# A change to a kernel

A Trainium2 kernel in raw Bass. Each change is traced through the code before it is run; then its result is given, and at the end why.

## The inputs

From the reference program:

~~~python
D_MODEL = 2048
BATCH = 1
SEQ = 256
DEPTH = 1
CHUNK = 64
EPS = 1e-6
S5_GROUPS = 32
S5_GROUP_DIM = 16
S5_WIDTH = S5_GROUPS * S5_GROUP_DIM
S5_STATE = 64
S5_DT_MIN = 1e-3
S5_DT_MAX = 1e-1
HG_HEADS = 6
HG_DK = 128
HG_DV = 128
HG_KEY_WIDTH = HG_HEADS * HG_DK
HG_WIDTH = HG_HEADS * HG_DV
ML_HEADS = 4
ML_DH = 192
ML_WIDTH = ML_HEADS * ML_DH
ML_CONV = 4
MIX_WIDTH = S5_WIDTH + HG_WIDTH + ML_WIDTH
N_BRANCH = 3
FFN_DIM = 5632
FFN_CONV = 3
IN_WIDTHS = (S5_WIDTH,
             HG_KEY_WIDTH, HG_KEY_WIDTH,
             HG_WIDTH, HG_WIDTH,
             ML_WIDTH, ML_WIDTH, ML_WIDTH,
             ML_HEADS, ML_HEADS,
             N_BRANCH * D_MODEL)
IN_TOTAL = 12040
_first_inputs = first_inputs
_narrow_inputs = first_inputs
MLA_HEADS = 8
Q_LORA = 512
KV_LORA = 512
QK_NOPE = 128
QK_ROPE = 64
V_DIM = 128
ROPE_THETA = 10000.0
Q_BLOCK = 128
DIL_HEADS = 8
DIL_DIM = 128
DIL_PATTERNS = ((128, 1), (512, 4), (2048, 16))
DIL_BLOCK = 64
N_BRANCH_2 = 2
def setup_inputs(seed=0):
    out = dict(first_inputs(seed))
    for name, value in second_inputs(seed + 1).items():
        if name != "x":
            out[name + "_2"] = value
    return out
def setup_inputs(seed=0):
    import zlib
    import numpy as np
    out = dict(_drawn_inputs(seed))
    spreads = {}
    factors = {'g_mix_2': 8.0,
     'b_gate_2': 8.0,
     'g_cq_2': 8.0,
     'w_uq_2': 8.0,
     'g_ckv_2': 8.0,
     'w_ukv_2': 6.286,
     'g_q_nope_2': 8.0,
     'g_q_rope_2': 8.0,
     'g_k_nope_2': 8.0,
     'g_k_rope_2': 8.0,
     'g_q_dil_2': 64.0,
     'g_k_dil_2': 64.0,
     'w_o_mla_2': 6.285,
     'g_ffn_2': 29.765}
    for name, (base, spread) in spreads.items():
        noise = np.random.default_rng([zlib.crc32(name.encode()), seed]).standard_normal(out[name].shape)
        drawn = base * np.exp(spread * noise) if base else spread * noise
        out[name] = __import__('jax').numpy.asarray(drawn.astype(out[name].dtype))
    for name, factor in factors.items():
        out[name] = (out[name] * factor).astype(out[name].dtype)
    return out
~~~

## The kernel

This version passes the check below. Parts that the changes do not touch are left out, as marked.

~~~python
from contextlib import ExitStack
import numpy as np
import concourse.bass as bass
from concourse import mybir
F32 = mybir.dt.float32
R32 = mybir.dt.float32r
I32 = mybir.dt.int32
ALU = mybir.AluOpType
ACT = mybir.ActivationFunctionType
AX = mybir.AxisListType
P = 128
T = 256
TB = T // P
D = 2048
KT = D // P
EPS = 1e-6
RING = 4
# ... lines 18 to 34 left out
HEADS = 8
# ... lines 36 to 55 left out
M_TILES = 34
# ... lines 57 to 79 left out
    def add(self, n=1):
        self.k += n
    def value(self):
        if self.i is None or self.per == 0:
            return self.base + self.k
        return self.i * self.per + (self.base + self.k)
    def enter(self, i, per):
        self.base, self.k, self.i, self.per = self.base + self.k, 0, i, per
    def leave(self, rounds):
        assert self.k == self.per, (self.k, self.per)
        self.base, self.k, self.i, self.per = self.base + self.per * rounds, 0, None, 0
class Units:
    def __init__(self, landed, rounded, lowered, consumed, drained):
        self.pos = 0
        self.landed, self.rounded, self.lowered, self.consumed, self.drained = (
            [Count(s) for s in sems] for sems in (landed, rounded, lowered, consumed, drained))
    def next(self, drained=True, split=False):
        s = self.pos % RING
        self.pos += 1
        self.landed[s].add(16)
        before, free = self.consumed[s].value(), self.drained[s].value()
        self.consumed[s].add()
        if split:
            self.rounded[s].add()
            self.lowered[s].add()
        if drained:
            self.drained[s].add()
        return s, self.landed[s].value(), before, self.consumed[s].value(), free
    def enter(self, i, turns=1, drained=1, split=0):
        self.turns = turns
        for counts, per in ((self.landed, 16), (self.rounded, split), (self.lowered, split),
                            (self.consumed, 1), (self.drained, drained)):
            for c in counts:
                c.enter(i, per * turns)
    def leave(self, n):
        self.pos += (n - 1) * self.turns * RING
        for c in self.landed + self.rounded + self.lowered + self.consumed + self.drained:
            c.leave(n)
    def skip(self, n, drained=True, split=False):
        for _ in range(n):
            self.next(drained, split)
    def align(self, slot):
        while self.pos % RING != slot:
            self.pos += 1
    def token_flags(self, odd):
        return [(q < 2) == odd for q in range(RING)]
    def token_banks(self, odd):
        return [(self.pos + q) % RING for q, kept in enumerate(self.token_flags(odd)) if kept]
    def skip_tokens(self, groups, first=False):
        for g in range(groups):
            for kept in self.token_flags((g % 2 == 1) != first):
                self.next(kept, True)
    def all_drained(self):
        return [(c.sem, c.value()) for c in self.drained]
def build(nc, t, out):
    with ExitStack() as ctx:
        def sb(name, shape, dt=F32):
            return ctx.enter_context(nc.sbuf_tensor(name, shape, dt))
        def alias(name, base, shape, at=0, more=0):
            return nc.alloc_sbuf_tensor_at(name, shape, R32, offset=base + at * T * 4 + more)
        ring = sb("ring", [P, RING, UNIT])
        ring_base = nc.sbuf_base - RING * UNIT * 4
        xT = sb("xT", [P, KT, T])
        hT = sb("hT", [P, KT, T])
        hT_base = nc.sbuf_base - KT * T * 4
        vec = sb("vec", [P, VCOLS])
        cst = sb("cst", [P, 3, P])
        sb("pick_gap", [P, 3 * (2 * HEADS - 1)])
        w_if = sb("w_if", [P, KT, 32 + ML])
        ones = sb("ones", [P, P])
        acol = sb("acol", [P, TB, ML])
        lb = sb("lb", [P, 4, HG])
        s5c = sb("s5c", [P, 16, S5_STATES])
        s5p = sb("s5p", [P, S5_STEPS, 2, S5_STATES])
        rows_r = nc.alloc_sbuf_tensor_at("rows_r", [P, T], R32, offset=nc.sbuf_base - S5_STEPS * 2 * S5_STATES * 4)
        small = sb("small", [P, 2, 8])
        xms = sb("xms", [P, T])
        xrs = sb("xrs", [P, T])
        xtmp = sb("xtmp", [P, T])
        sb("arena_pad", [P, -nc.sbuf_base % 128 // 4])
        ARENA = (nc.sbuf_bytes_remaining - PICKS * 4 - 64) // 4 // 16 * 16
        arena = sb("arena", [P, ARENA])
        arena_base = nc.sbuf_base - ARENA * 4
        pick = sb("pick", [P, PICKS])
        row_sign, row_where = pick[:, 3 * ROW_PICK:3 * ROW_PICK + 1], pick[:, 3 * ROW_PICK + 1:]
        row_sel = ctx.enter_context(nc.sbuf_tensor("row_sel", [P, HEADS], R32))
        def tiles(at, n):
            assert at + n * T <= ARENA, (at + n * T, ARENA)
# ... lines 168 to 174 stand in the diff
        in2_late = alias("in2_late", arena_base, [P, KT - LATE, 2, T], 0)
        in2 = [part[:, k] for part, n in ((in2_early, 8), (in2_mid, 3), (in2_next, 1), (in2_late, KT - LATE))
               for k in range(n)]
        in2_high, in2_low = [x[:, 0] for x in in2], [x[:, 1] for x in in2]
        out_both = alias("out_both", arena_base, [P, 2, KT, T], 46)
        out_high, out_low = out_both[:, 0], out_both[:, 1]
        y_high, y_low = alias("y_high", arena_base, [P, 12, T], 4), alias("y_low", arena_base, [P, M_TILES, T], 0)
        u_high = alias("u_high", arena_base, [P, S5_TILES, T], 127)
        h_high, h_low = alias("h_high", arena_base, [P, KT, T], 46), alias("h_low", hT_base, [P, KT, T])
        half_raw = ring[:, 0:2].rearrange("p s (q c) -> p (s q) c", c=HALF)
        half_low = alias("half_low", ring_base, [P, RING, HALF])
        half_high = alias("half_high", ring_base, [P, RING, HALF], 2 * UNIT // T)
        y2_all, y2_band = alias("y2_all", arena_base, [P, HEADS, T], 0), alias("y2_band", arena_base, [P, HEADS, T], 26)
        y2_low = alias("y2_low", arena_base, [P, 26, T], 0)
        up_early, up_late = alias("up_early", hT_base, [P, 8, 2, T]), alias("up_late", arena_base, [P, 8, 2, T], 78)
        ups = [part[:, k] for part in (up_early, up_late) for k in range(8)]
        acts_both = alias("acts_both", arena_base, [P, 2, FF_TILES, T], 0)
        acts_low, acts_high = acts_both[:, 0], acts_both[:, 1]
        MT = tiles(0, M_TILES)
        VN = arena[:, 34 * T:46 * T].rearrange("p (b h c) -> p b h c", b=TB, c=P)
        W = 94 * T
        CONV, CA, QH, KH = tiles(78 * T, 6), MT[:, CX0:CX0 + 6], tiles(W + 6 * T, 6), tiles(W + 12 * T, 6)
        rows = arena[0:ML, W + 18 * T:W + 24 * T].rearrange("p (k t) -> p k t", t=T)
        MB, TH = tiles(W + 24 * T, 4), tiles(W + 28 * T, 4)
        PM = arena[:, W:W + 6 * T].rearrange("p (h c) -> p h c", h=ML)
        HH, MSQ = CA, QH
        HK, HPR, HX1 = tiles(W, 6), tiles(W + 6 * T, 6), tiles(W + 12 * T, 6)
        HX0, HF, HQ = MT[:, CX0:CX0 + 6], MT[:, F0:F0 + 6], MT[:, Q0:Q0 + 6]
        PD = tiles(W + 18 * T, 6)
        PO = arena[:, W + 24 * T:W + 27 * T].rearrange("p (h c) -> p h c", h=HG)
        hmask = arena[:, W + 33 * T:W + 37 * T].bitcast(I32).rearrange("p (l c) -> p l c", l=8)
        HO, HSQ = HX1, HX0
        SR, SI = tiles(W, 4), tiles(W + 4 * T, 4)
        turns = [(tiles(82 * T, 4), tiles(86 * T, 4))] + [(tiles(W + 16 * T, 4), tiles(W + 20 * T, 4))] * 3
        tmp_r, tmp_i = tiles(W + 24 * T, 4), tiles(W + 28 * T, 4)
        GA = tiles(W + 33 * T, 4)
        s5_b, s5_c = arena[:, 12 * T:16 * T], arena[:, W + 12 * T:W + 16 * T]
        c_re, c_im, c_new, c_tmp = (arena[:, a * T:(a + 2) * T].rearrange("p (n c) -> p n c", c=S5_ROWS)
                                    for a in (106, 108, 102, 104))
        powers = arena[:, 90 * T:94 * T].rearrange("p (j n a) -> p j n a", j=4, a=S5_SIDE)
        ACTS = tiles(0, FF_TILES)
        cv = tiles(127 * T, 4)
        sum2, square2 = arena[:, 129 * T:130 * T], arena[:, 130 * T:131 * T]
        final_rs, mix2_rs = arena[:, 42 * T:43 * T], arena[:, 43 * T:44 * T]
        in2_rs = arena[:, 44 * T:45 * T]
        P2 = tiles(8 * T, 26)
        VD = arena[:, 34 * T:42 * T].rearrange("p (b h c) -> p b h c", b=TB, c=P)
        G2 = tiles(46 * T, GATES2)
        out_sum = tiles(62 * T, KT)
        QN, QR, KN = tiles(0, 8), tiles(127 * T, 4), tiles(78 * T, 8)
        VM = arena[:, 86 * T:94 * T].rearrange("p (b h c) -> p b h c", b=TB, c=P)
        SQE, MSE, RSE = tiles(78 * T, 8), tiles(86 * T, 1), tiles(87 * T, 1)
        SQ, MS, RS = tiles(94 * T, 8), tiles(102 * T, 8), tiles(110 * T, 8)
        band = tiles(118 * T, 6)
        CQ, CKV, KR = P2[:, 0:4], P2[:, 4:8], P2[:, 8:10]
        QD, KD = P2[:, 10:18], P2[:, 18:26]
        OA = P2[:, 0:8]
        sel_pairs = alias("sel_pairs", arena_base, [P, HEADS // 2, P], 110)
        ES = [SQ[:, 0:2], SQ[:, 2:4]]
        PS = [SQ[:, 4:6], SQ[:, 6:8]]
        BS = [RS[:, 4:6], RS[:, 6:8]]
        bank = [ctx.enter_context(nc.psum_tensor(f"bank{i}", [P, 2, T], F32)) for i in range(4)]
        late = ctx.enter_context(nc.psum_tensor("late", [P, 4, 2, T], F32))
        bank += [late[:, i] for i in range(4)]
        bank_row = [b[:].rearrange("p a t -> p (a t)") for b in bank]
        def sem(name):
            return ctx.enter_context(nc.semaphore(name))
        landed = [sem(f"unit_landed{s}") for s in range(RING)]
        rounded = [sem(f"unit_rounded{s}") for s in range(RING)]
        lowered = [sem(f"unit_lowered{s}") for s in range(RING)]
        consumed = [sem(f"unit_consumed{s}") for s in range(RING)]
        drained = [sem(f"bank_drained{s}") for s in range(RING)]
        x_landed = [sem(f"x_landed{g}") for g in range(4)]
        gain_landed, vec_landed, cst_landed = sem("mix_norm_landed"), sem("vec_landed"), sem("cst_landed")
        start_rounded, start_lowered = sem("start_rounded"), sem("start_lowered")
        start_squared, start_summed = sem("start_squared"), sem("start_squares_summed")
        factor_turned, mix_done, h_normed = sem("token_factor_turned"), sem("mix_function_done"), sem("h_normalised")
        hmask_landed, band_landed, x_stored = sem("hmask_landed"), sem("band_landed"), sem("x_stored")
        ones_set = sem("ones_set")
        dve_chain, act_chain = sem("dve_chain"), sem("act_chain")
# ... lines 255 to 313 left out
        squares = [xrs, xtmp]
        X_NORM = dict(src=xT, ms=xms, rs=xrs, groups=[None], n=D)
# ... lines 316 to 444 left out
        def _(pe):
# ... lines 446 to 462 left out
            def unit_split(body, bank_used=True):
                s, _, _, _, free = units.next(split=True)
                pe.wait_ge(lowered[s], units.lowered[s].value())
                if bank_used and (not isinstance(free, int) or free > 0):
                    pe.wait_ge(drained[s], free)
                body(s).then_inc(consumed[s], 1)
# ... lines 469 to 474 left out
            def rounds_split(n, body):
                with pe.Fori(0, n) as i:
                    units.enter(i, split=1)
                    for j in range(RING):
                        unit_split(body)
                units.leave(n)
            def mm3(o, s, c, high, low, first, last):
                c = slice(c * P, (c + 1) * P)
                mm(o, w_high[:, s, c], high, first, False)
                mm(o, w_high[:, s, c], low, False, False)
                return mm(o, w_low[:, s, c], high, False, last)
            def each(x):
                return [x[:, k] for k in range(KT)]
            def project_pairs(pairs, waits=None):
                def body(s):
                    for k in range(KT):
                        if waits:
                            waits(k)
                        c = slice(k * P, (k + 1) * P)
                        mm(bank[s][:], w_high[:, s, c], pairs[k], k == 0, False)
                        last = mm(bank[s][:, 0], w_low[:, s, c], pairs[k][:, 0], False, k == KT - 1)
                    return last
                return body
            def project_split(high, low, waits=None, at=0):
                def body(s):
                    for k in range(KT):
                        if waits:
                            waits(k)
                        last = mm3(bank[at + s][:, 0], s, k, high[k], low[k], k == 0, k == KT - 1)
                    return last
                return body
            merges = [0]
            def merged_out(both):
# ... lines 508 to 512 left out
                unit_split(project_pairs(pairs, waits))
                for j in range(3):
                    unit_split(project_pairs(pairs))
                rounds_split(3, project_pairs(pairs))
# ... lines 517 to 520 left out
            def tokens(odd, high, low):
# ... lines 522 to 524 left out
                for q, kept in enumerate(units.token_flags(odd)):
                    s, _, _, _, _ = units.next(kept, True)
                    pe.wait_ge(lowered[s], units.lowered[s].value())
                    for b in range(TB):
                        o, tok = bank_row[banks[b]], slice(b * P, (b + 1) * P)
                        for j in range(4):
                            k, c = 4 * q + j, slice(512 * j, 512 * (j + 1))
                            mm(o, high[k][:, tok], w_high[:, s, c], k == 0, False)
                            mm(o, high[k][:, tok], w_low[:, s, c], False, False)
                            last = mm(o, low[k][:, tok], w_high[:, s, c], False, k == KT - 1)
# ... lines 535 to 539 left out
            def raw_unit(project, second=False):
# ... lines 541 to 544 left out
                unit_split(project(waits))
# ... lines 546 to 552 left out
                    pe.wait_ge(raw_summed2, KT - 1)
                    mm(bank[5][:, 0], ones[:], sum2).then_inc(norm_summed, 1)
                    norm[0] += 1
            other_sums = [0]
            def sum_squares():
                n = NORMS[norm[0]]
                norm[0] += 1
                other_sums[0] += 1
                pe.wait_ge(norm_squared, other_sums[0])
                if "rows" in n:
                    heads, pieces = len(n["groups"]), len(n["groups"][0])
                    for k in range(pieces):
                        for h in range(heads):
                            one, sq = n["groups"][h][k]
                            q = 32 * (h % 4)
                            last = mm(bank[4][q:q + 32, 0], one, sq, k == 0 and h < 4,
                                      k == pieces - 1 and h >= heads - 4)
                    last.then_inc(norm_summed, 1)
                    return
                for g, parts in enumerate(n["groups"]):
                    for k, (one, sq) in enumerate(parts):
                        last = mm(bank[4 + g // 2][:, g % 2], one, sq, k == 0, k == len(parts) - 1)
                last.then_inc(norm_summed, 1)
            casts = [0]
            def spread_rows():
                rows_ = NORMS[norm[0] - 1]["rows"]
                casts[0] += 1
                pe.wait_ge(norm_rows, casts[0])
                pe.wait_ge(sel_made, 1)
                for h in range(rows_):
                    last = mm(bank[4 + h // 2][:, h % 2], row_sel[:, h:h + 1].broadcast_to([P, P]), rows_r[:])
                last.then_inc(norm_spread, 1)
            def spread_pairs():
                casts[0] += 1
                pe.wait_ge(norm_rows, casts[0])
                for g in range(HEADS // 2):
                    last = mm(bank[4 + g // 2][:, g % 2], sel_pairs[:, g], rows_r[:])
                last.then_inc(norm_spread, 1)
            def rows_back():
                pe.wait_ge(norm_done, norm[0])
            def banks_back():
                pe.wait_ge(norm_mean, norm[0])
            def turn_factor(factor):
                for b in range(TB):
                    c = slice(b * ML, (b + 1) * ML)
                    last = mm(bank[RING + 1][:, 1, c], factor[0:ML, b * P:(b + 1) * P], ident[0:ML, 0:ML])
                last.then_inc(factor_turned, 1)
            def down(m):
                pe.wait_ge(acts_lowered, SPLIT_UP * (m + 1))
                with pe.Fori(0, 8) as i:
                    units.enter(i, turns=2, drained=0, split=1)
                    for c in down_free:
                        c.enter(i, 1)
                    for b in range(2):
                        pe.wait_ge(down_drained[b], down_free[b].value())
                        down_free[b].add()
                        for q in range(4):
                            s, _, _, _, _ = units.next(False, split=True)
                            pe.wait_ge(lowered[s], units.lowered[s].value())
                            for k in range(DOWN):
                                n = q * DOWN + k
                                if n == SPLIT_UP:
                                    pe.wait_ge(last_acts_lowered, 2 * m + 1)
                                if n == FF_TILES - 2:
                                    pe.wait_ge(last_acts_lowered, 2 * m + 2)
                                c = slice(k * P, (k + 1) * P)
                                mm(bank[4 + b][:], w_high[:, s, c], acts_both[:, :, n], n == 0, False)
                                last = mm(bank[4 + b][:, 1], w_low[:, s, c], acts_high[:, n], False, n == FF_TILES - 1)
                            last.then_inc(consumed[s], 1)
                units.leave(8)
                for c in down_free:
                    c.leave(8)
            mix_highs, mix_lows = each(mix_high), each(mix_low)
            unit_split(project_split(mix_highs, mix_lows, lambda k: pe.wait_ge(start_lowered, k + 1), at=RING))
            for j in range(1, RING):
                unit_split(project_split(mix_highs, mix_lows, at=RING))
                if j == 2:
                    norm[0] += 1
                    pe.wait_ge(ones_set, 1)
                    pe.wait_ge(start_summed, 1)
# ... lines 633 to 648 stand in the diff
            last.then_inc(if_summed, 1)
            halves = Units(half_landed, half_rounded, half_lowered, half_consumed, drained)
            halves.drained = units.drained
            def take_half():
                s, there, _, _, _ = halves.next(False)
                pe.wait_ge(half_landed[s], there)
                return s
            def gate():
                at = (halves.pos + 1) % RING
                free = halves.drained[at].value()
                if free > 0:
                    pe.wait_ge(drained[at], free)
                for half in range(2):
                    s, _, _, _, _ = halves.next(half == 1, True)
                    pe.wait_ge(half_rounded[s], halves.rounded[s].value())
                    for j in range(KT // 2):
                        k, c = KT // 2 * half + j, slice(j * P, (j + 1) * P)
                        mm(bank[at][:, 0], half_high[:, s, c], h_high[:, k], k == 0, False)
                        mm(bank[at][:, 0], half_high[:, s, c], h_low[:, k], False, False)
                    pe.wait_ge(half_lowered[s], halves.lowered[s].value())
                    for j in range(KT // 2):
                        k, c = KT // 2 * half + j, slice(j * P, (j + 1) * P)
                        last = mm(bank[at][:, 0], half_low[:, s, c], h_high[:, k], False, k == KT - 1)
                    last.then_inc(half_consumed[s], 1)
            pe.wait_ge(conv_act, 1)
            for part in range(2):
                if part:
                    pe.wait_ge(qk_ready, 1)
                for h in range(ML):
                    if h % 2 == 0:
                        s = take_half()
                    for o, q0, q1, e in PIECES[h]:
                        for n, (k, _, _, _) in enumerate(PIECES[h]):
                            c = (2 * (h % 2) + n) * ML_DH + e
                            last = mm(bank[4 + o // 2][q0:q1, o % 2], half_raw[:, s, c:c + q1 - q0], CA[:, k],
                                      n == 0, n == 1)
                    if h % 2:
                        last.then_inc(half_consumed[s], 1)
            pe.wait_ge(h_lowered, RING)
            gate()
            pe.wait_ge(rows_ready, 1)
            pe.wait_ge(qk_ready, 2)
            for b in range(TB):
                mm(bank[4][:, 0, b * ML:(b + 1) * ML], rows[:, 2, b * P:(b + 1) * P], ident[0:ML, 0:ML])
            for h in range(ML):
                last = mm(bank[5 + h // 2][:, h % 2], spread(h, ML), rows[:, 3])
            last.then_inc(cast_done, 1)
            gate()
            pe.wait_ge(rows_thr, 1)
            pe.wait_ge(cast_taken, 1)
            for h in range(ML):
                last = mm(bank[5 + h // 2][:, h % 2], spread(h, ML), rows[:, 5])
            last.then_inc(cast_done, 1)
            gate()
            pe.wait_ge(cast_taken, 2)
            for h in range(ML):
                for b in range(TB):
                    for n, (k, p0, p1, _) in enumerate(PIECES[h]):
                        last = mm(bank[4 + h][:, b, b * P:T], KH[p0:p1, k, b * P:(b + 1) * P],
                                  QH[p0:p1, k, b * P:T], n == 0, n == 1)
                last.then_inc(ml_scored, 1)
            gate()
            pe.wait_ge(ml_p, ML)
            for h in range(ML):
                mm(bank[4 + h // 2][:, h % 2], ones[:], PM[:, h, 0:T], True, False)
                last = mm(bank[4 + h // 2][:, h % 2, P:T], ones[:], PM[:, h, T:T + P], False, True)
            last.then_inc(ml_den, 1)
            gate()
            pe.wait_ge(ml_den_taken, 1)
            vals = VN[:, :, 6:12].rearrange("p b h c -> p b (h c)")
            for h in range(ML):
                for k, p0, p1, e in PIECES[h]:
                    c = h * ML_DH + e
                    mm(bank[4 + k // 2][p0:p1, k % 2], vals[:, 0, c:c + p1 - p0], PM[:, h, 0:T], True, False)
                    last = mm(bank[4 + k // 2][p0:p1, k % 2, P:T], vals[:, 1, c:c + p1 - p0],
                              PM[:, h, T:T + P], False, True)
            last.then_inc(ml_num, 1)
            gate()
            sum_squares()
            gate()
# ... lines 729 to 759 left out
            def s5_feed(f):
                if f:
                    pe.wait_ge(s5_in, f)
                for part in range(2):
                    c = (4 * (f // 2) + 2 * part + f % 2) * P
                    for n in range(4):
                        r = slice(S5_ROWS * n, S5_ROWS * (n + 1))
                        last = mm(bank[4 + n][:, part], s5_b[r, c:c + P], MT[r, U0 + f])
# ... lines 768 to 830 left out
            for j in range(2):
                unit_split(branches)
            rounds_split(3, branches)
            merged_out(out_both)
            raw_unit(lambda waits: project_pairs(ups, waits))
            for j in range(3):
                unit_split(project_pairs(ups))
            rounds_split(21, project_pairs(ups))
            down(0)
            raw_unit(lambda waits: project_pairs(in2, waits), second=True)
            unit_split(project_pairs(in2))
            rounds_split(2, project_pairs(in2))
# ... lines 843 to 845 left out
            rounds_split(4, project_pairs(in2))
            for g in range(GATES2):
                unit_split(project_pairs(in2))
# ... lines 849 to 970 left out
            for j in range(3):
                unit_split(branches2)
            rounds_split(3, branches2)
            merged_out(out_both)
            raw_unit(lambda waits: project_pairs(ups, waits))
            for j in range(3):
                unit_split(project_pairs(ups))
            rounds_split(21, project_pairs(ups))
            down(1)
        @block.scalar
        def _(act):
# ... lines 982 to 985 left out
            def link(ins):
                ins.then_inc(act_chain, 1)
                chain.add()
                act.wait_ge(act_chain, chain.value())
# ... lines 990 to 1027 left out
            def round_merged(n, high, whole):
                s, _, _, _, free = units.next()
                act.wait_ge(drained[s], free + 1)
                A(high[:, n], whole[:, n], ACT.Copy).then_inc(merged_rounded, 1)
            def merge(high, whole, split):
                if not split:
                    ahead.skip(units.pos + KT - ahead.pos, False)
                for n in range(KT):
                    if split or n >= KT - AHEAD:
                        round_weights(UNIT)
                    if n:
                        round_merged(n - 1, high, whole)
                round_merged(KT - 1, high, whole)
# ... lines 1041 to 1045 left out
            def round_raw(gain):
                norm[0] += 1
                def high(n):
# ... lines 1049 to 1051 left out
                for n in range(KT):
                    round_weights(UNIT)
                    if n:
                        high(n - 1)
                        square_raw(n - 1)
                high(KT - 1)
                square_raw(KT - 1)
                raws[0] += 1
            def round_down_raw():
                def high(n):
                    A(in2_high[n], xT[:, n], ACT.Copy, scale=s5c[:, 0, n:n + 1]).then_inc(raw_rounded, 1)
                act.wait_ge(gains_made, 1)
                for n in range(KT):
                    for q in range(4):
                        s, _, _, there, _ = units.next(False)
                        round_weights(DOWN * P if 4 * n + q + AHEAD < 4 * KT else UNIT)
                        if n == KT - 1 and q == 0:
                            act.wait_ge(consumed[s], there)
                            for k in range(LATE, KT - 1):
                                high(k)
                    act.wait_ge(down_drained[n % 2], 1 + n // 2 + 1)
                    if n < LATE or n == KT - 1:
                        high(n)
# ... lines 1075 to 1086 left out
            def root(at=None):
# ... lines 1088 to 1090 left out
                if "rows" in n:
                    m, r = xms[:], xrs[:]
                else:
                    m, r = ((n[k][:] if n[k] in (xms, xrs) else n[k]) for k in ("ms", "rs"))
# ... lines 1095 to 1099 left out
            for g in range(4):
                act.wait_ge(x_landed[g], 16)
                for k in range(4 * g, 4 * g + 4):
                    A(mix_high[:, k], xT[:, k], ACT.Copy, scale=v("mix_norm", k)).then_inc(start_rounded, 1)
# ... lines 1104 to 1133 left out
            def apply(n, function):
                s, _, _, _, free = units.next()
                act.wait_ge(drained[s], free + 1)
                A(MT[:, n], MT[:, n], function).then_inc(mix_done, 1)
# ... lines 1138 to 1233 left out
            for m, at in enumerate((Q0, O0)):
                A(y_high[:, 6 * m:6 * m + 6], MT[:, at:at + 6], ACT.Copy).then_inc(y_rounded, 1)
# ... lines 1236 to 1247 left out
            for f in range(S5_TILES):
                last = A(MT[:, U0 + f], bank[4 + f // 2][:, f % 2], ACT.Sigmoid, bias=v("b_glu", f))
# ... lines 1250 to 1252 left out
            A(u_high[:], MT[:, U0:U0 + S5_TILES], ACT.Copy).then_inc(y_rounded, 1)
# ... lines 1254 to 1393 left out
            def keep(i):
                h = HEAD_ORDER[i]
                act.wait_ge(at_out, i + 1)
                high, whole = (y2_all, OA) if h < HEADS else (y2_band, QD)
                A(high[:, h % HEADS], bank[OUTPUT][:, 0], ACT.Copy).then_inc(y2_rounded, 1)
# ... lines 1399 to 1425 left out
        def _(dve):
# ... lines 1427 to 1431 left out
            def link(ins):
                ins.then_inc(dve_chain, 1)
                chain.add()
                dve.wait_ge(dve_chain, chain.value())
            def stt(o, a, s, b, op0=M, op1=M, **kw):
                return V.scalar_tensor_tensor(out=o, in0=a, scalar=s, in1=b, op0=op0, op1=op1, **kw)
            def tt(o, a, b, op=M):
                return V.tensor_tensor(o, a, b, op)
# ... lines 1440 to 1445 left out
            def reciprocal_root():
# ... lines 1447 to 1459 left out
                refine(ms, rs, xtmp[:] if one else n["sq"][:, 0:G_])
# ... lines 1461 to 1468 left out
            def rows_out():
                rs, tmp = xrs[:], xtmp[:]
# ... lines 1471 to 1495 left out
            for k in range(KT):
                dve.wait_ge(start_rounded, k + 1)
                stt(mix_low[:, k], xT[:, k], v("mix_norm", k), mix_high[:, k].bitcast(F32), M, SUB)\
# ... lines 1499 to 1513 left out
            refine(xms[:], xrs[:], xtmp[:])
            V.tensor_copy(xtmp[:, 0:1], xrs[:, 0:1]).then_inc(norm_done, 1)
# ... lines 1516 to 1525 left out
                link(stt(o, k, -PI_LO, o, M, ADD))
                link(V.tensor_scalar(o, o, shift, PI_IN, ADD, MIN))
                return V.tensor_scalar(o, o, -PI_IN, None, MAX)
            def unit_modulus(re, im):
                link(tt(den, re, re))
                link(tt(t1, im, im))
                link(tt(den, den, t1, ADD))
                link(V.tensor_scalar(den, den, -0.5, 1.5, M, ADD))
                link(tt(re, re, den))
                link(tt(im, im, den))
            def s5_angles():
                dve.wait_ge(s5_fn, 1)
                link(tt(e_, lr, dt_))
                link(tt(th, li, dt_))
                reduced(r1, kk, 0.0)
            def s5_angles_shifted():
                reduced(r2, kc, float(np.pi / 2)).then_inc(s5_arg, 1)
                c = VAT["hg_lb"]
                tt(lb[:, 0], vec[:, c:c + HG], vec[:, c:c + HG], SUB).then_inc(lb_arg, 1)
            def hg_bounds():
                dve.wait_ge(lb_exp, 1)
                link(V.reciprocal(lb[:, 2], lb[:, 1]))
                link(tt(lb[:, 2], lb[:, 2], lb[:, 1]))
                link(tt(lb[:, 0], lb[:, 2], lb[:, 2], SUB))
                link(V.tensor_scalar(lb[:, 1], lb[:, 0], -1.0, 1.0, M, ADD))
            def s5_first_power():
                dve.wait_ge(s5_fn, 2)
                link(tt(zr, mag, cs))
                link(tt(zi, mag, sn))
                link(V.tensor_copy(s5p[:, 0, 0], cs))
                link(V.tensor_copy(s5p[:, 0, 1], sn))
                unit_modulus(s5p[:, 0, 0], s5p[:, 0, 1])
            def s5_power(k):
                a, b = s5p[:, k - 1], s5p[:, k]
                link(tt(t1, a[:, 1], a[:, 1]))
                link(tt(b[:, 0], a[:, 0], a[:, 0]))
                link(tt(b[:, 0], b[:, 0], t1, SUB))
                link(stt(b[:, 1], a[:, 0], 2.0, a[:, 1]))
                unit_modulus(b[:, 0], b[:, 1])
            def s5_table(j, k):
                tmp = xtmp[:].rearrange("p (n a) -> p n a", a=S5_SIDE)
                if k == 0:
                    link(V.memset(powers[:, 2 * j, :, 0:1], 1.0))
                    link(V.memset(powers[:, 2 * j + 1, :, 0:1], 0.0))
                d = 1 << k
                re, im = powers[:, 2 * j, :, 0:d], powers[:, 2 * j + 1, :, 0:d]
                to_re, to_im = powers[:, 2 * j, :, d:2 * d], powers[:, 2 * j + 1, :, d:2 * d]
                cw, sw = (s5p[:, 4 * j + k, c].rearrange("p (n o) -> p n o", o=1)
                          .broadcast_to([P, S5_STATES, d]) for c in range(2))
                link(tt(to_re, re, cw))
                link(tt(tmp[:, :, 0:d], im, sw))
                link(tt(to_re, to_re, tmp[:, :, 0:d], SUB))
                link(tt(to_im, re, sw))
                link(tt(tmp[:, :, 0:d], im, cw))
                link(tt(to_im, to_im, tmp[:, :, 0:d], ADD))
            def s5_input_factors():
                link(tt(den, lr, lr))
                link(tt(t1, li, li))
                link(tt(den, den, t1, ADD))
                link(V.reciprocal(den, den))
                link(V.tensor_scalar(am1, zr, -1.0, None, ADD))
                link(tt(cr, am1, lr))
                link(tt(t1, zi, li))
                link(tt(cr, cr, t1, ADD))
                link(tt(cr, cr, den))
                link(tt(ci, zi, lr))
                link(tt(t1, am1, li))
                link(tt(ci, ci, t1, SUB))
                link(tt(ci, ci, den))
                link(V.tensor_scalar(nci, ci, -1.0, None, M))
            def ml_conv(k):
                x, o = MT[:, CX0 + k], CONV[:, k]
                w = [v("ml_conv", 5 * k + j) for j in range(5)]
                link(V.tensor_scalar(o, x, w[3], w[4], M, ADD))
                for j in range(1, 4):
                    last = stt(o[:, j:], x[:, 0:T - j], w[3 - j], o[:, j:], M, ADD)
                    if k < ML_TILES - 1 or j < 3:
                        link(last)
                return last
            def empty(u):
# ... lines 1606 to 1612 stand in the diff
                    lower_weights(UNIT)
                if u < 10 or u >= 22:
                    empty(u)
                if u == 9:
                    drained_all()
                    units.skip_tokens(3)
                if u == 2:
                    dve.wait_ge(vec_landed, 16)
                    s5_angles()
                if u == 3:
                    s5_angles_shifted()
                if u == 10:
                    hg_bounds()
                if u == 11:
                    s5_first_power()
                if 12 <= u < 20:
                    s5_power(u - 11) if u - 11 < S5_STEPS else s5_input_factors()
                if 20 <= u < 20 + ML_TILES:
                    last = ml_conv(u - 20)
                    if u == 19 + ML_TILES:
                        last.then_inc(conv_ready, 1)
                if 20 + ML_TILES <= u < 28 + ML_TILES:
                    s5_table((u - 20 - ML_TILES) // 4, (u - 20 - ML_TILES) % 4)
                if u >= MIX - KT:
                    k = u - (MIX - KT)
                    stt(hT[:, k], xT[:, k], v("mix_norm", k), xrs[:]).then_inc(h_normed, 1)
            drained_all()
            dve.wait_ge(mix_done, 24)
            half_units = Units(half_landed, half_rounded, half_lowered, half_consumed, drained)
            half_units.skip(4, False)
            def lower_gate():
                for half in range(2):
                    s, _, _, _, _ = half_units.next(False, split=True)
                    dve.wait_ge(half_rounded[s], half_units.rounded[s].value())
                    tt(half_low[:, s], half_raw[:, s], half_high[:, s].bitcast(F32), SUB).then_inc(half_lowered[s], 1)
            dve.wait_ge(if_summed, 1)
            link(V.tensor_scalar(rows[:, 2], bank[7][0:ML, 0], v("b_ig", 0, ML), None, ADD))
            link(V.tensor_scalar(rows[:, 3], bank[7][32:32 + ML, 0], v("b_fg", 0, ML), None, ADD))
            stt(rows[:, 0], rows[:, 3], -1.0, rows[:, 3], M, MAX).then_inc(rows_abs, 1)
            link(V.tensor_scalar(rows[:, 3], rows[:, 3], 0.0, None, MIN))
            for q in range(RING):
                k = slice(4 * q, 4 * q + 4)
                dve.wait_ge(h_rounded, q + 1)
                tt(h_low[:, k], hT[:, k], h_high[:, k].bitcast(F32), SUB).then_inc(h_lowered, 1)
            dve.wait_ge(rows_log, 1)
            link(tt(rows[:, 3], rows[:, 3], rows[:, 0], SUB))
            link(V.memset(rows[:, 4], 1.0))
            link(V.tensor_tensor_scan(rows[:, 1], rows[:, 4], rows[:, 3], 0.0, M, ADD))
            link(tt(rows[:, 2], rows[:, 2], rows[:, 1], SUB))
            link(V.tensor_tensor_scan(rows[:, 3], rows[:, 2], rows[:, 2], 0.0, MAX, MAX))
            tt(rows[:, 4], rows[:, 1], rows[:, 3], ADD).then_inc(rows_ready, 1)
            lower_gate()
            lower_gate()
            dve.wait_ge(qk_ready, 2)
            dve.wait_ge(cast_taken, 1)
            for h in range(ML):
                V.tensor_scalar(PM[:, h, 0:T], MB[:, h], acol[:, 0, h:h + 1], 0.0, SUB, MAX)
                V.tensor_scalar(PM[:, h, T:], MB[:, h, P:], acol[:, 1, h:h + 1], 0.0, SUB, MAX).then_inc(ml_arg, 1)
            lower_gate()
            def s5_turn(f, part):
                four = slice(4 * f, 4 * f + 4)
                size = [P, 4, S5_SIDE, S5_SIDE]
                lo_c, lo_s = (powers[:, j, four].rearrange("p n (o a) -> p n o a", o=1).broadcast_to(size)
                              for j in (0, 1))
                hi_c, hi_s = (powers[:, j, four].rearrange("p n (a o) -> p n a o", o=1).broadcast_to(size)
                              for j in (2, 3))
                c4, s4, t4 = (x.rearrange("p n (a b) -> p n a b", b=S5_SIDE) for x in (*turns[f], tiles((4 if f else 74) * T, 4)))
                if part == 0:
                    link(tt(c4, hi_c, lo_c))
                    link(tt(t4, hi_s, lo_s))
                    link(tt(c4, c4, t4, SUB))
                else:
                    link(tt(s4, hi_c, lo_s))
                    link(tt(t4, hi_s, lo_c))
                    link(tt(s4, s4, t4, ADD))
            s5_turn(0, 0)
            s5_turn(0, 1)
            lower_gate()
            dve.wait_ge(cst_landed, 48)
            for h in range(ML):
# ... lines 1693 to 1747 left out
            tt(MT[:, O0:O0 + 6], HH, MT[:, O0:O0 + 6]).then_inc(norm_done, 1)
# ... lines 1749 to 1776 left out
            tt(HQ, HO, MT[:, OG0:OG0 + 6]).then_inc(norm_done, 1)
# ... lines 1778 to 1790 left out
            def s5_kept(f):
                dve.wait_ge(s5_out, f + 1)
                link(stt(GA[:, f], MT[:, U0 + f], v("s5_d", f), bank[0][:, 0], M, ADD))
# ... lines 1794 to 1836 left out
            for m, at in enumerate((Q0, O0)):
                dve.wait_ge(y_rounded, m + 1)
                tt(y_low[:, at:at + 6], MT[:, at:at + 6], y_high[:, 6 * m:6 * m + 6].bitcast(F32), SUB)\
# ... lines 1840 to 1844 left out
            tt(MT[:, U0:U0 + 4], MT[:, U0:U0 + 4], GA).then_inc(s5_done, 1)
            lower_weights(UNIT)
            dve.wait_ge(y_rounded, 3)
            tt(y_low[:, U0:U0 + S5_TILES], MT[:, U0:U0 + S5_TILES], u_high[:].bitcast(F32), SUB).then_inc(y_lowered, 1)
            merges = [0]
            def merge(pair, third, high, low, split):
# ... lines 1851 to 1854 left out
                def lower_merged(n):
                    dve.wait_ge(merged_rounded, KT * base + n + 1)
                    tt(low[:, n], out_sum[:, n], high[:, n].bitcast(F32), SUB).then_inc(merged_lowered, 1)
# ... lines 1858 to 1882 left out
            def lower_raw(n, high, low, gain):
                dve.wait_ge(raw_rounded, KT * raws[0] + n + 1)
                stt(low, xT[:, n], gain, high.bitcast(F32), M, SUB).then_inc(raw_lowered, 1)
# ... lines 1886 to 1892 left out
            def residual_raw(gain):
                def low(n):
                    lower_raw(n, ups[n][:, 0], ups[n][:, 1], v(gain, n))
                for n in range(KT):
                    s, _, _, there, free = units.next()
                    lower_weights(UNIT)
                    if n > 1:
                        low(n - 2)
                        sum_raw(n - 2)
                    if n == KT - 1:
                        low(n - 1)
# ... lines 1904 to 1909 left out
                low(KT - 1)
                sum_raw(KT - 1)
                raws[0] += 1
            def raw_root():
                rs = reciprocal_root()
                V.tensor_copy(xtmp[:, 0:1], rs[:, 0:1]).then_inc(norm_done, 1)
# ... lines 1916 to 1922 left out
            def down_raw():
                def low(n):
                    lower_raw(n, in2_high[n], in2_low[n], s5c[:, 0, n:n + 1])
                for n in range(KT):
                    b = n % 2
                    for q in range(4):
                        s, _, _, there, _ = units.next(False)
                        lower_weights(DOWN * P if 4 * n + q + AHEAD < 4 * KT else UNIT)
                        if n == KT - 1 and q == 1:
                            for k in range(LATE, KT - 1):
                                low(k)
# ... lines 1934 to 1936 left out
                    if n < LATE or n == KT - 1:
                        low(n)
# ... lines 1939 to 1974 left out
            def convolved(n, half, o, s):
                def w(c):
                    return vec[:, bass.ds(n * 4 + (VAT["ffn_conv"] + c), 1)]
                x = xtmp[:]
# ... lines 1979 to 1982 left out
                link(tt(x, x, xrs[:]))
# ... lines 1984 to 1994 left out
            def scaled(n, half, o, s):
# ... lines 1996 to 1999 left out
                made_half(tt(o, o, xrs[:]), half)
# ... lines 2001 to 2050 left out
            refine(xms[:], xrs[:], xtmp[:], to=final_rs)
            V.tensor_copy(xtmp[:, 0:1], final_rs[:, 0:1]).then_inc(norm_done, 1)
# ... lines 2053 to 2062 left out
            refine(xms[:], xrs[:], xtmp[:], to=mix2_rs)
            link(tt(in2_rs, final_rs, mix2_rs))
            V.tensor_copy(xtmp[:, 0:1], in2_rs[:, 0:1]).then_inc(norm_done, 1)
# ... lines 2066 to 2109 left out
            def pair_factored(o, s):
                tt(o, bank[s][:, 0], in2_rs)
                tt(xtmp[:], bank[s][:, 1], in2_rs).then_inc(drained[s], 1)
                dve.wait_ge(drained[s], units.drained[s].value())
                return tt(o, o, xtmp[:], ADD)
# ... lines 2115 to 2176 left out
            def lower_output(i):
# ... lines 2178 to 2180 left out
                y, low, high = ((OA[:, h], y2_low[:, 8 + h], y2_all[:, h]) if h < HEADS else
                                (QD[:, h - HEADS], y2_low[:, 10 + h], y2_band[:, h - HEADS]))
                tt(low, y, high.bitcast(F32), SUB).then_inc(y2_lowered, 1)
# ... lines 2184 to 2231 left out
        def _(pool):
            acts = Count(acts_rounded)
            def lower(low, whole, high):
                return nc.gpsimd.tensor_tensor(low, whole, high.bitcast(F32), ALU.subtract)
# ... lines 2236 to 2386 left out
~~~

## The check

Each version is built for the chip and then run in the instruction-level simulator with its race detector on. The run must end, and the outputs must be finite and agree with the reference within bounds. A version can fail by a data race, a semaphore race, a deadlock, NaN or inf, wrong values, a read of memory that it has not written, or a refusal by the build. The simulator fills memory that was never written with NaN and refuses most reads of bytes that still belong to an earlier tile.

## Change 1, to the kernel above

~~~diff
--- before.py
+++ after.py
@@ -168,7 +168,8 @@
             return arena[:, at:at + n * T].rearrange("p (k t) -> p k t", t=T)
         w_low = alias("w_low", ring_base, [P, RING, UNIT])
         w_high = alias("w_high", arena_base, [P, RING, UNIT], 94, W_SHIFT)
-        mix_high, mix_low = (alias(f"mix_{n}", arena_base, [P, KT, T], a) for n, a in (("high", 46), ("low", 62)))
+        mix_both = alias("mix_both", arena_base, [P, 2, KT, T], 46)
+        mix_high, mix_low = mix_both[:, 0], mix_both[:, 1]
         in2_early = alias("in2_early", hT_base, [P, 8, 2, T])
         in2_mid = alias("in2_mid", arena_base, [P, 3, 2, T], 88)
         in2_next = alias("in2_next", arena_base, [P, 1, 2, T], 127)
@@ -633,16 +634,17 @@
                     for k in range(4):
                         last = mm(bank[RING][:, 1], ones[:], hT[:, k], k == 0, k == 3)
                     last.then_inc(norm_summed, 1)
+            mix_pairs = [mix_both[:, :, k] for k in range(KT)]
             for j in range(RING):
-                unit_split(project_split(mix_highs, mix_lows), bank_used=False)
-            unit_split(project_split(mix_highs, mix_lows))
+                unit_split(project_pairs(mix_pairs), bank_used=False)
+            unit_split(project_pairs(mix_pairs))
             pe.wait_ge(cst_landed, 48)
             pe.wait_ge(norm_done, 1)
             turn_factor(xrs)
-            unit_split(project_split(mix_highs, mix_lows))
+            unit_split(project_pairs(mix_pairs))
             for g in range(3):
                 tokens(g % 2 == 1, mix_highs, mix_lows)
-            rounds_split(6, project_split(mix_highs, mix_lows))
+            rounds_split(6, project_pairs(mix_pairs))
             pe.wait_ge(h_normed, KT)
             for k in range(KT):
                 last = mm(bank[7][0:32 + ML, 0], w_if[:, k], hT[:, k], k == 0, k == KT - 1)
@@ -1606,7 +1608,13 @@
                 s, _, _, there, _ = units.next()
                 dve.wait_ge(consumed[s], there)
                 n = u if u < 10 else u - 12
-                tt(MT[:, n], bank[s + RING if u < RING else s][:, 0], xrs[:]).then_inc(drained[s], 1)
+                if u < RING:
+                    tt(MT[:, n], bank[s + RING][:, 0], xrs[:]).then_inc(drained[s], 1)
+                    return
+                tt(MT[:, n], bank[s][:, 0], xrs[:])
+                tt(xtmp[:], bank[s][:, 1], xrs[:]).then_inc(drained[s], 1)
+                dve.wait_ge(drained[s], units.drained[s].value())
+                link(tt(MT[:, n], MT[:, n], xtmp[:], ADD))
             MIX = 46
             for u in range(MIX):
                 while ahead.pos < min(MIX, max(u + AHEAD + 1, u // 2 + 6)):
~~~

### Trace

1. The diff, hunk by hunk.
 - Hunk 1: `mix_high` and `mix_low` become the halves of one alias `mix_both`, [P, 2, KT, T] at tile 46 of the arena.
 - Hunk 2 (PE): units 4 to 7, unit 8, unit 9 and the six rounds after the token groups go from `project_split` to `project_pairs(mix_pairs)`. They now write both halves of `bank[s]`. Units 0 to 3 (`at=RING`) and the tokens stay.
 - Hunk 3 (DVE, `empty`): for u < 4 there is one multiply, as before. For u >= 4 there are two multiplies, into `MT[:, n]` and `xtmp`, with `drained[s]` raised by the second. A wait on `drained[s]` and a linked add into `MT[:, n]` follow.

2. Hunk 1, addresses. Half 0 starts at tile 46. Half 1 starts KT = 16 tiles later, at 62. Those are the old bases, and the end is tile 78 both times. The writers `A(mix_high[:, k], ...)` and `stt(mix_low[:, k], ...)` fill the same bytes under views of the same tensor. Nothing moves, and R32 is kept by `alias`.

3. Hunk 2, operand shapes. `mix_both[:, :, k]` is [P, 2, T] with a step of 16 * 256 elements between halves, so 512 moving columns. The output `bank[s][:]` is [P, 2, T] fp32, 2048 bytes, exactly one bank. This stays within the one-bank limit of the Trainium skill's PSUM page. Partitions come from dim 0 alone. `pairs[k][:, 0]` is the high part, [P, T].

4. Hunk 2, sums. Half 0 receives w_high*high + w_low*high, and half 1 receives w_high*low. Their sum is the same three products as `mm3`. At k == 0 the first matmul covers the full bank with first = True, which clears and overwrites both halves. The w_low matmul then adds in half 0. Half 1 gets its later adds from the first matmul of each k. The values are right provided both halves are added.

5. Hunk 2, bank reuse. Units 0 to 3 use banks 4 to 7, units 4 to 7 use banks 0 to 3. Does `bank_used=False` still hold with half 1 written? No printed matmul before unit 4 touches banks 0 to 3; the square sums go to `bank[RING][:, 1]`, bank 4. Unit 8 is on slot 0, and `free` is the count after units 0 and 4, so 2. `drained[0]` reaches 2 when the second multiply of u = 4 finishes, which is the last reader of bank 0. The bank is safe against the next matmul. `turn_factor` writes bank 5 half 1 after unit 8, and u = 1's read of bank 5 precedes u = 4's increment in the DVE queue.

6. Hunk 2, waits. Each new unit keeps `lowered[s]`, and there is no per-k wait. Units 4 onward need all of mix_low, which unit 0 has already waited for through `start_lowered` up to k + 1 = 16. That closes the input side.

7. Hunk 3, DVE alone. For u = 4: s = 0, `units.next()` makes `drained[0]` 2, n = 4. The first multiply writes MT 4, the second writes `xtmp` and raises `drained[0]` to 2, then the wait for 2. The vector queue is strict FIFO, so the multiply into MT 4 is ahead of the one that signals. The add reads both after the wait, and `link` holds the queue until the add is done. The next `empty` therefore cannot overwrite `xtmp` too early.

8. `xtmp` beside its other users. `s5_table` uses it as `tmp` at u = 26 to 33, after `empty(u)` has ended in a link, and itself ends every step in a link. The refine before the loop and `tensor_copy(xtmp[:, 0:1], ...)` are DVE work that comes earlier. Use of `xtmp` by another engine during this phase would be in lines left out, so it stays open.

9. Who else takes `drained[s]` as a signal? Besides PE, the scalar engine does, in `apply`:
 `s, _, _, _, free = units.next()`, `act.wait_ge(drained[s], free + 1)`, `A(MT[:, n], MT[:, n], function).then_inc(mix_done, 1)`.
 Before the change, `drained[s]` came from the instruction that finished `MT[:, n]`, so the wait covered the data. Now it comes from the multiply into `xtmp`, and `tt(MT[:, n], MT[:, n], xtmp[:], ADD)` follows it.

10. Is `apply` used on units with u >= 4? DVE waits for `mix_done` 24 after the loop, so 24 tiles get a function. MIX is 46, of which 12 are token units, leaving 34 tiles. Only tiles 0 to 3 come from u < RING. At least 20 of the 24 applied tiles are thus emptied by the new path. The call list itself is left out, but this count does not depend on it.

11. A middle trip, u = 30: n = 18, s = 2. If tile 18 is an applied one, let `drained[2]` reach value v by the `xtmp` multiply. ACT's wait for v passes at the same time as DVE's. ACT reads and writes MT 18 in place while DVE's add reads and writes MT 18. DVE waits on its own `drained` and `act_chain`'s counterpart `dve_chain`, and ACT waits on `drained` alone; no edge joins the add to the activation in either direction. The final trip, u = 45 with n = 33, has the same structure.

12. Could `drained_all()` or `mix_done` close it? Both are waits of DVE after the whole loop, so they order later DVE work only. Nothing printed makes ACT wait on `dve_chain`. If the activation goes first, the add puts w_high*low on top of the function's output; if between, part is lost. The error in value is small or not, but the conflict exists on every schedule as an unordered pair.

13. Weighing. Addresses, shapes, bank reuse and the DVE chain hold. There is no circular wait: in the new lines DVE waits for its own newest increment of `drained[s]`, and the earlier ones counted are its own or ones that PE has waited for before raising `consumed[s]`. The met-first fault is the early `drained[s]`, which releases ACT's in-place function on `MT[:, n]` against the DVE add. The forecast is a data race on the arena, reported by the race detector before any output comparison.

Verdict before the run: it fails with a data race (chance of passing: 4 in 100).

### Result

The version failed with a data race.

~~~text
RaceCondition: Single-core race (core 0)
READ(arena) without proper synchronization with prior op WRITE(arena) which is DVE instruction #204, but this READ is only synchronized with DVE instructions through #203.
Prior Instruction I-11836 : DVE TensorTensor wait:S[bank_drained2]>=4 out=[dt.float32@arena_set+2560:[[33616, 128], [1, 256]]] in=[dt.float32@arena_set+2560:[[33616, 128], [1, 256]], dt.float32@xtmp_set:[[256, 128], [1, 256]]] op=AluOpType.add  update:S[dve_chain]++1
Current Instruction I-9502 : ACT Activation out=[dt.float32@arena_set:R[Activation_tmp_9500][[33616, 128], [1, 256]]] in=[dt.float32@arena_set:R[Activation_tmp_9500][[33616, 128], [1, 256]], 0, 1, 0] func=ActivationFunctionType.Sigmoid  update:S[mix_function_done]++1
~~~

## Trying a fix

Step 9 found it. The prior write is DVE #204, the add into tile 10 (arena offset 2560 = 10 * 256), at u = 22 on slot 2. The current read, the Sigmoid of `apply`, is covered only through #203, the `xtmp` multiply that raises `bank_drained2` to 4.

~~~diff
--- before.py
+++ after.py
@@ -1613,7 +1613,7 @@
                     return
                 tt(MT[:, n], bank[s][:, 0], xrs[:])
-                tt(xtmp[:], bank[s][:, 1], xrs[:]).then_inc(drained[s], 1)
+                link(tt(xtmp[:], bank[s][:, 1], xrs[:]))
+                tt(MT[:, n], MT[:, n], xtmp[:], ADD).then_inc(drained[s], 1)
                 dve.wait_ge(drained[s], units.drained[s].value())
-                link(tt(MT[:, n], MT[:, n], xtmp[:], ADD))
             MIX = 46
             for u in range(MIX):
~~~

`drained[s]` now comes from the add, so ACT sees the finished tile and PE still waits past both bank reads. The link orders the multiplies before the add, and the last wait keeps the next `xtmp` write behind it. Each unit still adds one to `dve_chain` and one to `drained[s]`, and no circular wait appears. A use of `xtmp` in a left-out line remains the main risk. Chance of passing: 90 in 100.

The patched version passed the check.

The run bears out that the add is the write that ACT's wait must cover; the patched version was not run on a chip. The patch cures the fault and keeps the paired matmuls. It gives up an overlap: PE now waits for the add too, although its bank is free after the second multiply. A separate semaphore for the finished tile, with `apply` waiting on it, would keep that overlap.

## Why change 1 failed

The deciding rule comes from the code and the Trainium skill's architecture page: engines run in parallel, and a semaphore covers only what completed before its increment. In the passing kernel the single multiply that finished `MT[:, n]` carried the increment, so bank free and tile final were one event. A chip could apply the Sigmoid to an unfinished sum, or lose an update; not run.

The trace in hindsight. The forecast was right. Steps 9 to 11 decided it.

Step 12 is false in "Both are waits of DVE after the whole loop": `drained_all()` also stands inside the loop, at `u == 9`. It is still a DVE wait and orders no ACT read, so the finding stands.

Step 10 inferred the applied tiles from `mix_done` 24 because the call list is left out; the message bears it out for one tile of the new path. Step 8 left other users of `xtmp` open; the patched version keeps the same `xtmp` writes and passes, which settles that for the detector only. The same pass supports the pair arithmetic and bank reuse of steps 3 to 7.

To carry over. When one instruction that finishes a buffer is split into several, find every engine that waits on its semaphore, and check that the increment each one waits for comes no earlier than the last write or the last PSUM read that it relies on. One semaphore may serve all of them, or each may have its own.
